# A change to a kernel

A Trainium2 kernel in Tile. Each change is traced through the code before it is run; then its result is given, and at the end why.

## The reference

~~~python
import math
import jax, jax.numpy as jnp
from jax import lax
import numpy as np
D_MODEL = 2048
BATCH = 1
SEQ = 256
DEPTH = 1
N_HEADS = 16
QK_NOPE_DIM = 128
ROPE_DIM = 64
V_HEAD_DIM = 128
Q_LORA_RANK = 512
KV_LORA_RANK = 512
MLA_WIDTH = N_HEADS * V_HEAD_DIM
CONV_WIDTH = D_MODEL
CONV_K = 3
ROPE_THETA = 10000.0
RMS_EPS = 1e-6
BLOCK_Q = 128
IN_SPLIT = [
    Q_LORA_RANK,
    KV_LORA_RANK,
    ROPE_DIM,
    MLA_WIDTH,
    CONV_WIDTH,
    CONV_WIDTH,
    CONV_WIDTH,
    CONV_WIDTH,
    D_MODEL,
    D_MODEL,
]
IN_TOTAL = sum(IN_SPLIT)
kernel_name = "hybrid_mla_shortconv_gated_merge"
def _rmsnorm(x, g):
    xf = x.astype(jnp.float32)
    r = lax.rsqrt(jnp.mean(xf * xf, axis=-1, keepdims=True) + RMS_EPS)
    return (xf * r * g.astype(jnp.float32)).astype(x.dtype)
def _rope_tables(positions):
    inv_freq = ROPE_THETA ** (-jnp.arange(0, ROPE_DIM, 2, dtype=jnp.float32) / ROPE_DIM)
    ang = positions.astype(jnp.float32)[..., None] * inv_freq
    return jnp.cos(ang), jnp.sin(ang)
def _apply_rope(x, cos, sin):
    xf = x.astype(jnp.float32)
    x1, x2 = jnp.split(xf, 2, axis=-1)
    out = jnp.concatenate([x1 * cos - x2 * sin, x1 * sin + x2 * cos], axis=-1)
    return out.astype(x.dtype)
def _causal_mla_attention(q_nope, q_rope, k_nope, k_rope, v):
    b, s, h, _ = q_nope.shape
    nb = s // BLOCK_Q
    scale = 1.0 / math.sqrt(QK_NOPE_DIM + ROPE_DIM)
    qn_blocks = q_nope.reshape(b, nb, BLOCK_Q, h, QK_NOPE_DIM).transpose(1, 0, 2, 3, 4)
    qr_blocks = q_rope.reshape(b, nb, BLOCK_Q, h, ROPE_DIM).transpose(1, 0, 2, 3, 4)
    key_pos = jnp.arange(s, dtype=jnp.int32)
    def one_block(args):
        qn, qr, blk = args
        sc = (jnp.einsum('bqhd,bkhd->bhqk', qn, k_nope)
              + jnp.einsum('bqhr,bkr->bhqk', qr, k_rope)).astype(jnp.float32) * scale
        q_pos = blk * BLOCK_Q + jnp.arange(BLOCK_Q, dtype=jnp.int32)
        mask = key_pos[None, :] <= q_pos[:, None]
        sc = jnp.where(mask[None, None], sc, -jnp.inf)
        p = jax.nn.softmax(sc, axis=-1).astype(v.dtype)
        return jnp.einsum('bhqk,bkhd->bqhd', p, v)
    out = lax.map(one_block, (qn_blocks, qr_blocks, jnp.arange(nb, dtype=jnp.int32)))
    return out.transpose(1, 0, 2, 3, 4).reshape(b, s, h, V_HEAD_DIM)
def setup_inputs(seed: int = 0) -> dict:
    key = jax.random.key(seed)
    ks = jax.random.split(key, 16)
    f32 = jnp.float32
    def w(k, shape, fan_in):
        return jax.random.normal(k, shape, f32) * (fan_in ** -0.5)
    def gain(k, n):
        return 1.0 + 0.02 * jax.random.normal(k, (n,), f32)
    x = jax.random.normal(ks[0], (BATCH, SEQ, D_MODEL), f32)
    start = jax.random.randint(ks[1], (BATCH, 1), 0, 1024, dtype=jnp.int32)
    positions = start + jnp.arange(SEQ, dtype=jnp.int32)[None, :]
    return {
        "x": x,
        "positions": positions,
        "pre_norm_g": gain(ks[2], D_MODEL),
        "w_in": w(ks[3], (D_MODEL, IN_TOTAL), D_MODEL),
        "q_a_norm_g": gain(ks[4], Q_LORA_RANK),
        "w_q_b": w(ks[5], (Q_LORA_RANK, N_HEADS * (QK_NOPE_DIM + ROPE_DIM)), Q_LORA_RANK),
        "kv_a_norm_g": gain(ks[6], KV_LORA_RANK),
        "w_kv_b": w(ks[7], (KV_LORA_RANK, N_HEADS * (QK_NOPE_DIM + V_HEAD_DIM)), KV_LORA_RANK),
        "conv_w": w(ks[8], (CONV_K, CONV_WIDTH), CONV_K),
        "w_o_mla": w(ks[9], (MLA_WIDTH, D_MODEL), MLA_WIDTH),
        "w_o_conv": w(ks[10], (CONV_WIDTH, D_MODEL), CONV_WIDTH),
        "w_out": w(ks[11], (D_MODEL, D_MODEL), D_MODEL),
        "post_norm_g": gain(ks[12], D_MODEL),
    }
def reference(x, positions, pre_norm_g, w_in, q_a_norm_g, w_q_b, kv_a_norm_g, w_kv_b,
              conv_w, w_o_mla, w_o_conv, w_out, post_norm_g):
    b, s, _ = x.shape
    cos, sin = _rope_tables(positions)
    for _layer in range(DEPTH):
        h = _rmsnorm(x, pre_norm_g)
        proj = jnp.einsum('bsd,de->bse', h, w_in)
        cuts = [int(c) for c in np.cumsum(IN_SPLIT)[:-1]]
        (q_a, c_kv, k_rope, z_mla, c_in, b_gate, c_gate, z_conv,
         g_mla, g_conv) = jnp.split(proj, cuts, axis=-1)
        q = jnp.einsum('bsr,re->bse', _rmsnorm(q_a, q_a_norm_g), w_q_b)
        q = q.reshape(b, s, N_HEADS, QK_NOPE_DIM + ROPE_DIM)
        q_nope, q_rope = q[..., :QK_NOPE_DIM], q[..., QK_NOPE_DIM:]
        kv = jnp.einsum('bsr,re->bse', _rmsnorm(c_kv, kv_a_norm_g), w_kv_b)
        kv = kv.reshape(b, s, N_HEADS, QK_NOPE_DIM + V_HEAD_DIM)
        k_nope, v = kv[..., :QK_NOPE_DIM], kv[..., QK_NOPE_DIM:]
        q_rope = _apply_rope(q_rope, cos[:, :, None, :], sin[:, :, None, :])
        k_rope = _apply_rope(k_rope, cos, sin)
        attn = _causal_mla_attention(q_nope, q_rope, k_nope, k_rope, v)
        attn = attn.reshape(b, s, MLA_WIDTH) * jax.nn.silu(z_mla)
        y_mla = jnp.einsum('bse,ed->bsd', attn, w_o_mla)
        u = c_gate * c_in
        u_pad = jnp.pad(u, ((0, 0), (CONV_K - 1, 0), (0, 0)))
        conv = sum(conv_w[k] * u_pad[:, k:k + s] for k in range(CONV_K))
        y_conv = jnp.einsum('bse,ed->bsd', b_gate * conv * jax.nn.silu(z_conv), w_o_conv)
        merged = jax.nn.sigmoid(g_mla) * y_mla + jax.nn.sigmoid(g_conv) * y_conv
        out = jnp.einsum('bsd,de->bse', merged, w_out)
        x = x + _rmsnorm(out, post_norm_g)
    return x
_drawn_inputs = setup_inputs
def setup_inputs(seed=0):
    import zlib
    import numpy as np
    out = dict(_drawn_inputs(seed))
    spreads = {}
    factors = {'q_a_norm_g': 8.0, 'kv_a_norm_g': 8.0, 'post_norm_g': 4.103}
    for name, (base, spread) in spreads.items():
        noise = np.random.default_rng([zlib.crc32(name.encode()), seed]).standard_normal(out[name].shape)
        drawn = base * np.exp(spread * noise) if base else spread * noise
        out[name] = __import__('jax').numpy.asarray(drawn.astype(out[name].dtype))
    for name, factor in factors.items():
        out[name] = (out[name] * factor).astype(out[name].dtype)
    return out
~~~

## The kernel

This version passes the check below. Parts that the changes do not touch are left out, as marked.

~~~python
import math
from contextlib import ExitStack
import numpy as np
import concourse.bass as bass
import concourse.tile as tile
from concourse import mybir
from concourse._compat import with_exitstack
from concourse.masks import make_causal_mask, make_identity
F32 = mybir.dt.float32
F32R = mybir.dt.float32r
I32 = mybir.dt.int32
AF = mybir.ActivationFunctionType
ALU = mybir.AluOpType
PSUM = bass.MemoryType.PSUM
P = 128
S = 256
NT = S // P
D = 2048
KD = D // P
H = 16
# ... lines 21 to 23 left out
R = 512
KR = R // P
HG = 2
NG = H // HG
HV = 4
NV = H // HV
# ... lines 30 to 32 left out
UNIT = 2048
LINE = 32
HALF = UNIT // 2
SQ = S // 4
XW = S + R
PV = {}
# ... lines 39 to 49 left out
def _parts_exact(bits, n):
# ... lines 51 to 53 left out
    for _ in range(n):
# ... lines 55 to 57 left out
        out.append(float(c))
# ... lines 59 to 65 left out
def tile_layer(ctx: ExitStack, tc: tile.TileContext, xw, w0, xb, x, pos, pvec, post_g, wc, wz, wcv, wkr, wqk, wqr, wv, cwr, wsq, xf, out):
# ... lines 67 to 77 left out
    wpool = ctx.enter_context(tc.tile_pool(name="wpool", bufs=1))
    psum = ctx.enter_context(tc.tile_pool(name="psum", bufs=1, space=PSUM))
    dram = ctx.enter_context(tc.tile_pool(name="dram", bufs=1, space=bass.MemoryType.DRAM))
    plan = []
    def add(ap, width=UNIT):
        plan.append((ap, width))
        return len(plan) - 1
    u_qa = [add(xw[i - 3] if i > 2 else None, 2 * XW) for i in range(KD // 2)]
    u_ckv = [add(wc[k]) for k in range(4)]
    u_kr = add(wkr, HALF)
    u_gate, u_head, u_grp = [[0] * 4 for _ in range(NV)], [[0] * 4 for _ in range(H)], {}
    made = {h: [] for h in range(H)}
    for h in range(H):
        g, second = divmod(h, HG)
        if g + 1 < NG:
            made[h].append(("a" if second else "r", g + 1))
    first = [("a", 0), ("r", 0), ("v", 0)]
    order = []
    for h in range(H):
# ... lines 97 to 99 left out
            order += [("z", 4 * (h // HV) + 3)]
        order += (first if h == 0 else []) + [(h, 0), (h, 1), (h, 2)] + made[h] + [(h, 3)]
    for i, j in order:
        if i == "z":
            u_gate[j // 4][j % 4] = add(wz[j // 4, j % 4])
        elif i in ("a", "r", "v"):
# ... lines 106 to 111 stand in the diff
            u_d[c][n][k] = add(wsq[n, c, k])
    out_order = [(0, 0), (0, 1), (1, 0), (1, 1), (0, 2), (1, 2), (0, 3), (1, 3)]
# ... lines 114 to 120 stand in the diff
        if t is None:
            t = wpool.tile([P, UNIT], F32, name=f"raw{i}", tag="raw", bufs=3)
        if i == 0:
            pieces = [(S, XW, w0), (XW, 2 * XW, xb[0])]
        elif i in (1, 2):
            pieces = [(j * XW, (j + 1) * XW, xb[2 * i - 1 + j]) for j in range(2)]
        else:
# ... lines 128 to 134 stand in the diff
            tc.keep_in_program_order(nc.sync.dma_start(out=tables_pi, in_=pos))
        if i == u_ckv[1]:
            tc.keep_in_program_order(nc.sync.dma_start(out=x_tok, in_=x))
    def split_unit(i):
        t, w = raws.pop(i), plan[i][1]
        parts = []
        if i == u_kr:
            t = t[:, :w].rearrange("p (k c) -> p k c", k=KD)
            for h in range(2):
                both = wpool.tile([P, HALF], F32R, name=f"whi{i}_{h}", tag="whi", bufs=5)
                both = both[:, :].rearrange("p (k j c) -> p k j c", k=KD // 2, j=2)
                ks = slice(h * KD // 2, (h + 1) * KD // 2)
                split_act(both[:, :, 0], both[:, :, 1], t[:, ks])
                parts.append(both.rearrange("p k j c -> p k (j c)"))
            splits[i] = parts
            return
        if i <= u_qa[-1]:
            hi, lo = (wpool.tile([P, HALF], F32R, name=f"{o}{i}", tag=o, bufs=5) for o in ("whi", "wlo"))
            for j in range(2):
                k, o = 2 * i + j, j * XW
                src = x_first if k == 0 else t[:, o : o + S]
                split_scaled(x_both, src, k)
                split_act(hi[:, j * R : (j + 1) * R], lo[:, j * R : (j + 1) * R], t[:, o + S : o + XW], True)
            splits[i] = [(hi, lo)]
            return
        for h in range(0, w, HALF):
            n = min(HALF, w - h)
            if u_out[3, 0] <= i < u_out[3, 3]:
                both = spool.tile([P, 2, HALF], F32R, name=f"whl{i}_{h}", tag=LAST[len(last_parts)], bufs=1)
                last_parts.append(both)
                hi, lo = both[:, 0, :], both[:, 1, :]
            else:
                hi = wpool.tile([P, HALF], F32R, name=f"whi{i}_{h}", tag="whi", bufs=5)
                lo = wpool.tile([P, HALF], F32R, name=f"wlo{i}_{h}", tag="wlo", bufs=5)
            split_act(hi[:, :n], lo[:, :n], t[:, h : h + n], i == u_head[0][1], i in (u_grp["r", 0], u_grp["v", 0], u_head[0][0]))
            parts.append((hi, lo))
        splits[i] = parts
    def ahead(i, raw=3, split=1):
        while done["raw"] < min(i + raw, done["end"]):
            load_raw(done["raw"])
            done["raw"] += 1
        while done["split"] < min(i + 1 + split, done["end"]):
            while done["raw"] <= done["split"]:
                load_raw(done["raw"])
                done["raw"] += 1
            split_unit(done["split"])
            done["split"] += 1
    def take(i):
        ahead(i)
        return pieces(splits.pop(i))
    def pieces(parts):
        def piece(j, n):
            o = j * n
            h, o = o // HALF, o % HALF
            return parts[h][0][:, o : o + n], parts[h][1][:, o : o + n]
        return piece
    def bank(name, tag="mm", bufs=4):
        return psum.tile([P, 512], F32, name=name, tag=tag, bufs=bufs)
    def product(ps, a, b, first, last, **kw):
        (ah, al), (bh, bl) = a, b
        matmul(ps, ah, bh, start=first, stop=False, **kw)
        matmul(ps, ah, bl, start=False, stop=False, **kw)
        matmul(ps, al, bh, start=False, stop=last, **kw)
    def first_parts(blocks):
        for ps, w, both, first, _ in blocks:
            matmul(ps[:, :], w[0], both, start=first, stop=False)
    def second_parts(blocks):
        for ps, w, both, _, last in blocks:
            matmul(ps[:, :S], w[1], both[:, :S], start=False, stop=last)
    def split_act(hi, lo, src, keep=False, later=False):
        a = nc.scalar.activation(hi, src, AF.Copy)
        b = nc.vector.tensor_tensor(lo, src, hi.bitcast(F32), op=ALU.subtract)
# ... lines 207 to 213 left out
    def col(name, k=0):
        o, _ = PV[name]
# ... lines 216 to 225 left out
    for _ in range(8):
# ... lines 227 to 236 left out
    def both_tile(n, i):
        return hp.tile([P, 4, 2 * S], F32R, name=f"{n}_both{i}", tag=f"both{i}", bufs=1)
    class Both:
        def __init__(self, n):
            self.tiles = [both_tile(n, i) for i in range(4)]
# ... lines 242 to 273 left out
    def turned(src, via, n, far=None, queue=nc.gpsimd):
# ... lines 275 to 277 left out
        if far is None:
            far = dram.tile([P, P * n], F32, name="far", tag=f"far{n}", bufs=4)[:, :]
# ... lines 280 to 304 left out
        for t, (src, junk) in enumerate(chunks):
# ... lines 306 to 313 left out
    def input_norm():
# ... lines 315 to 319 left out
        rt = temp("r_turned", (P, LINE), bufs=1)
        temp("pad_n", (P, S - LINE), bufs=1)
        nc.vector.transpose(rt[:, :], r_both[:, :])
        far = dram.tile([NT, S // NT], F32, name="far_r")
# ... lines 324 to 337 left out
    for n, shape, bufs in (("qn_hi", (P, HG, S), 1), ("qn_lo", (P, HG, S), 1), ("kn", (P, 2, HG, S), 1), ("qr", (P, HG, S), 2)):
# ... lines 339 to 377 left out
        for dst, src in ((cos_t, n1), (sin_t, n2)):
# ... lines 379 to 388 left out
    def rope(src, dst, keep=False):
        a, b = temp("rp_a", bufs=1), temp("rp_b", bufs=1)
        first = nc.vector.tensor_tensor(a[:, :], src, cos_t[:, :], op=ALU.mult)
# ... lines 392 to 400 left out
        for i, ws, first, last in ((0, wh, True, False), (2, wh, False, False), (0, wl_, False, True)):
# ... lines 402 to 405 left out
    def latent_norm(name, pss, then=None):
# ... lines 407 to 415 left out
        far = dram.tile([P, NT * R], F32, name=f"far_{name}")
        for t in range(NT):
            nc.scalar.activation(f[:, t, :], pss[t][:, :], AF.Copy, scale=r[:, t : t + 1])
            go, _ = turned(f[:, t, :], temp("cw", (P, 512), bufs=2), 4, far[:, t * R : (t + 1) * R], nc.sync)
# ... lines 420 to 423 left out
    def latent_split(name, both, g):
        f = lat_f[name].rearrange("p t (i k x) -> p k t i x", i=4, k=KR)
        for k in range(KR):
            hi, lo = (both[:, k, o : o + S].rearrange("p (t i x) -> p t i x", t=NT, i=4) for o in (0, S))
# ... lines 428 to 434 left out
        ahead(u_qa[i], raw=3 + len(early), split=0)
# ... lines 436 to 467 left out
    def pair(name, shape, bufs=1):
# ... lines 469 to 522 left out
    def make(i, j, *more):
# ... lines 524 to 528 left out
    def scores(h):
# ... lines 530 to 533 left out
        mm = matmul
# ... lines 535 to 543 left out
    def softmax(h, sc, wide_sc, behind):
# ... lines 545 to 548 left out
        for dst, src in ((half, sc[:, P:S]), (wide_half, wide_sc[:, S:])):
            now = nc.scalar.activation(dst[:, :], src, AF.Copy)
            if behind:
                tc.keep_in_program_order(now)
        nc.vector.tensor_tensor(p[:, :P], sc[:, :P], half[:, :], op=ALU.add)
        nc.vector.tensor_tensor(p[:, :P], p[:, :P], mask[:, :P], op=ALU.add)
        nc.vector.tensor_tensor(p[:, P:], wide_sc[:, :S], wide_half[:, :], op=ALU.add)
        nc.vector.tensor_tensor(p[:, P:], p[:, P:], mask[:, P:], op=ALU.add)
        mx, sm, rs = temp("mx", (P, NT)), temp("sm", (P, NT)), temp("rs", (P, NT))
        nb = temp("nb", (P, NT))
        for t in range(NT):
            o = slice(t * P, (2 * t + 1) * P)
            nc.vector.reduce_max(mx[:, t : t + 1], p[:, o], axis=mybir.AxisListType.X)
        nc.vector.tensor_scalar(nb[:, :], mx[:, :], -SCALE, None, op0=ALU.mult)
        for t in range(NT):
            o = slice(t * P, (2 * t + 1) * P)
            nc.scalar.activation(
                p[:, o], p[:, o], AF.Exp, bias=nb[:, t : t + 1], scale=SCALE,
# ... lines 567 to 572 left out
        go, come = turned(p[:, :], temp("via", (P, 3 * P), bufs=1), 3)
        go()
        return p, lambda: come(p[:, :])
    def turn(p):
        pt = temp("pt", (P, 2, 3 * P), F32R, 1)
        hi, lo = (pt[:, j : j + 1, :].rearrange("p o (k q) -> p (o k) q", k=3) for j in range(2))
        split_act(quarters(hi), quarters(lo), by_rows(p[:, :], 3), True)
        return pt
    def values(h, pt):
# ... lines 582 to 585 left out
        both = o[:, :].rearrange("p (i q) -> p i q", i=2)
        mm = matmul
        mm(both, vv[0][:, 0, vs], pt[:, :, :S], start=True, stop=False)
        yield
        mm(o[:, :S], vv[1][:, 0, vs], pt[:, 0, :S], start=False, stop=False)
        mm(o[:, P:S], vv[1][:, 1, vs], pt[:, 0, S:], start=False, stop=False)
        mm(both[:, :, P:], vv[0][:, 1, vs], pt[:, :, S:], start=False, stop=True)
        at = at_t[:, h // HV, :, :].rearrange("p t (i k x) -> p t i k x", i=4, k=HV)[:, :, :, j, :]
        f = temp("f")
        whole(f[:, :], o)
        nc.vector.tensor_tensor(at, f[:, :].rearrange("p (t i x) -> p t i x", t=NT, i=4), at, op=ALU.mult)
        if j == HV - 1:
            g = h // HV
            tc.keep_in_program_order(
                nc.gpsimd.dma_start(out=far_at[g][:, :], in_=at_f[:, 4 * g : 4 * g + 4, :].rearrange("p k s -> p (k s)"))
            )
    at_t = at_f[:, :, :].rearrange("p (v t k) s -> p v t (k s)", v=NV, t=NT)
    far_at, far_cv, far_m = (
        [dram.tile([P, NT * 512], F32, name=f"far_{n}{g}") for g in range(4)] for n in ("at", "cv", "m")
# ... lines 605 to 612 left out
    def gates(v, i):
        if i == 0:
            z_ps["now"] = [bank(f"z{v}_{t}") for t in range(NT)]
        quarter(z_ps["now"], take(u_gate[v][i]), i)
    def gates_done(v):
        for t in range(NT):
            ps, g, r = z_ps["now"][t], at_t[:, v, t, :], r_col[:, t : t + 1]
            nc.scalar.activation(g, ps[:, :], AF.Sigmoid, scale=r)
            now = nc.vector.scalar_tensor_tensor(g, ps[:, :], r, g, op0=ALU.mult, op1=ALU.mult)
            if v == 0:
                tc.keep_in_program_order(now)
    def gates_turn(v, t):
        g = at_t[:, v, t, :]
        go, come = turned(g, temp("cw", (P, 512), bufs=2), 4)
        go()
        return lambda: come(g)
    cv_t = cv_f[:, :, :].rearrange("p (j t k) s -> p j t (k s)", j=4, t=NT)
    cv_ps = {}
    def channels(h, i):
        if i == 0:
# ... lines 633 to 638 stand in the diff
            ps, r = cv_ps["now"][t], r_col[:, t : t + 1]
            w, u = cv_w[:, t, :], cv_t[:, j, t, :]
            if n == 0:
                nc.scalar.activation(u, ps[:, :], AF.Copy, scale=r)
            elif n == 1:
                nc.vector.scalar_tensor_tensor(u, ps[:, :], r, u, op0=ALU.mult, op1=ALU.mult)
            elif n == 2:
# ... lines 646 to 651 left out
    def channels_join(j, t):
# ... lines 653 to 655 left out
        go, _ = turned(u, via, 4, far_cv[j][:, 512 * t : 512 * (t + 1)])
        go()
        return lambda: None
    def taps(j, t):
        u, parts = cv_t[:, j, t, :], []
        def bring(dst, src):
            tc.keep_in_program_order(nc.gpsimd.dma_start(out=dst, in_=src))
        for d in (1, 2):
# ... lines 664 to 669 left out
            parts.append(m[:, :])
# ... lines 671 to 674 left out
        def join(dst, a, b, op):
            tc.keep_in_program_order(nc.vector.tensor_tensor(dst, a, b, op=op))
# ... lines 677 to 680 left out
        join(parts[0], parts[0], parts[1], ALU.add)
# ... lines 682 to 684 left out
        join(u, u, parts[0], ALU.add)
        yield
    cv_w = bp.tile([P, NT, 512], F32, name="cv_w")
    KH = KD // 2
    FORMS = ("11", "5", "6", "7", "22", "3", "12")
    far_form = {n: dram.tile([P, KH * 2 * P], F32, name=f"far_form{n}") for n in FORMS}
    def make_forms():
        kq = KH // 2
        for c in range(2):
# ... lines 694 to 700 left out
            for i in range(2):
                for k in range(kq):
                    x = area[:, i, k, :]
                    nc.vector.scalar_tensor_tensor(
                        x, x, col("pre_g", KH * i + kq * c + k), r_x[:, :], op0=ALU.mult, op1=ALU.mult
# ... lines 706 to 709 left out
            u, w, f7, f3 = (
# ... lines 711 to 714 left out
            def part(n, src, sign=1.0):
                f = early_pool.tile([P, kq, 2, P], F32R, name=f"form{n}_{c}", tag="form", bufs=2)
                hi, lo = f[:, :, 0, :], f[:, :, 1, :]
                nc.scalar.activation(hi, src, AF.Copy, scale=sign)
                if sign == 1.0:
                    nc.vector.tensor_tensor(lo, src, hi.bitcast(F32), op=ALU.subtract)
                else:
                    nc.vector.scalar_tensor_tensor(lo, src, sign, hi.bitcast(F32), op0=ALU.mult, op1=ALU.subtract)
# ... lines 723 to 728 left out
            todo = (
                ("11", a11, 1.0, None), ("22", a22, 1.0, None), ("12", a12, 1.0, (u, a22, a21, ALU.subtract)),
                ("5", u, 1.0, (w, u, a11, ALU.add)), ("6", w, -1.0, (f7, a11, a21, ALU.subtract)),
                ("7", f7, 1.0, (f3, w, a12, ALU.subtract)), ("3", f3, 1.0, None),
            )
            for n, src, sign, following in todo:
                go = part(n, src, sign)
                if following:
                    tt(*following)
                yield
# ... lines 739 to 745 stand in the diff
                out=form[n][:, :, :, :].rearrange("p k j c -> p (k j c)").bitcast(F32), in_=far_form[n][:, :]
            )
        )
    form_steps = make_forms()
    tap, coming, ps_by_head = None, [], {}
    def arrive():
        coming.pop(0)()
    def score(h, later=False):
        made_here = scores(h)
        def rest():
            ps_by_head[h], come = made_here(later)
            coming.append(come)
        return rest if later else rest()
    for h in range(H):
        v, at = divmod(h, HV)
        if h == H - 2:
# ... lines 762 to 769 stand in the diff
                if v == 0 and i == 0:
                    ckv_come()
                elif v == 0 and i == 1:
                    key_rope()
                elif v == 0 and i == 2:
                    latent_split("qa", qa, "q_g")
                elif v and i == 0:
                    arrive()
                elif v and i == 1:
                    pt = turn(ps_by_head.pop(h - 1))
                    next(tap)
                elif v and i == 2:
                    o = values(h - 1, pt)
                    next(o)
                    finish_all(make("v", v))
# ... lines 785 to 793 left out
        if h == 0:
            ahead(u_grp["r", 0])
            for i in first:
                finish_all(make(*i))
        if at == 2:
# ... lines 799 to 802 left out
        if at in (1, 3) and h < H - 1:
            arrive()
        if at == 0:
            coming.append(gates_turn(v, 0))
        channels(h, 1)
        if at == 0:
            arrive()
            coming.append(gates_turn(v, 1))
        else:
            pt = turn(ps_by_head.pop(h - 1))
        if h == H - 2:
            score(h + 1)
        if at == 2 or h == H - 1:
            next(tap)
        if at == 2:
            arrive()
        if 0 < h < 8:
            next(form_steps)
        channels(h, 2)
# ... lines 822 to 829 stand in the diff
        for g in steps:
            next(g)
        if not at:
            arrive()
            if v:
                coming.append(channels_join(v - 1, 0))
        ahead_by_one = at in (0, 2) and h < H - 2
# ... lines 837 to 839 left out
        if h == H - 1:
            pt = turn(ps_by_head.pop(h))
# ... lines 842 to 844 left out
        if at == 2 or h == H - 1:
            next(tap)
        while len(coming) > ahead_by_one and h < H - 1:
            arrive()
        if h == H - 1:
            finish_all(values(h, pt))
        if at == 3:
            coming.append(channels_join(v, 1))
        if at == 1:
            tap = taps(v, 1)
            next(tap)
        elif at == 3 and h + 1 < H or h == H - 2:
            tap = taps(v, 0)
            next(tap)
    coming.append(channels_join(3, 0))
    while coming:
        arrive()
    bstack.close()
    fstack.close()
# ... lines 864 to 880 stand in the diff
        return wides.tile([P, 512], F32, name=name, tag=tag, bufs=bufs)
    kept = {}
    def keep(key, t):
        kept[key] = dram.tile([P, 512], F32, name="kept_" + "_".join(map(str, key)))
        queue = nc.gpsimd if key[0] == "m" else nc.scalar
        tc.keep_in_program_order(queue.dma_start(out=kept[key][:, :], in_=t[:, :]))
    def again(key, t):
        tc.keep_in_program_order(nc.gpsimd.dma_start(out=t[:, :], in_=kept[key][:, :]))
    seq, pending, now = [], {}, [0]
    def later(n, fn):
        pending.setdefault(now[0] + n, []).append(fn)
    def unit(load=None, split=None, mm=None, after=None):
        seq.append([load, split, mm, after])
    def plain(i, pss, both, kk, after=None):
        def load():
            if done["raw"] <= i:
                load_raw(i)
                done["raw"] += 1
        def split():
            if done["split"] <= i:
                split_unit(i)
                done["split"] += 1
            return pieces(splits.pop(i))
        def mm(w):
            if kk == 0:
                pss.extend(bank(f"sq{i}_{t}") for t in range(NT))
            for t in range(NT):
                for k4 in range(4):
                    a = [both(4 * kk + k4)[:, o + t * P : o + (t + 1) * P] for o in (0, S)]
                    product(pss[t][:, :], a, w(k4, 512), kk == 0 and k4 == 0, kk == 3 and k4 == 3)
        unit(load, split, mm, after)
    def block(c, n, both, afters, last):
        pss = []
        out = []
        for kk in range(4):
# ... lines 916 to 925 stand in the diff
        def split():
            for i in range(len(far)):
                for t in range(NT):
                    o = i * 1024 + t * 512
                    split_turned(box[0][:, o : o + 512], both[first + i], t)
        return [load, split, None, None]
    def split_turned(src, both, t):
        ts, lo = slice(t * P, (t + 1) * P), slice(t * P + S, (t + 1) * P + S)
        split_act(quarters(both[:, :, ts]), quarters(both[:, :, lo]), by_rows(src, 4))
# ... lines 935 to 939 left out
    def branch_block(c, both, n, combine):
        sums_of[n, c] = []
        def last(pss):
            for t in range(NT):
                sums_of[n, c].append(pss[t])
                meet((n, c), t, combine)
        return block(c, n, lambda k: both[k // 4][:, k % 4, :], {}, last)
# ... lines 947 to 952 left out
    def fetch():
        if wanted:
            c, t = wanted.pop(0)
            fetched[c, t] = wide(f"m{c}_{t}", "y", 2)
            again(("m", c, t), fetched[c, t])
    def merge(nc_, t):
        n, c = nc_
        g, m = gate_of[n, c, t], fetched.pop((c, t))
        nc.vector.tensor_tensor(g[:, :], sums_of[n, c][t][:, :], g[:, :], op=ALU.mult)
        nc.vector.tensor_tensor(m[:, :], m[:, :], g[:, :], op=ALU.add)
        go, _ = turned(m[:, :], g[:, :], 4, far_m[c][:, 512 * t : 512 * (t + 1)])
        go()
        fetch()
    sums_of, gate_of = {}, {}
    def paired(i, n, c, combine):
# ... lines 968 to 993 stand in the diff
            tag, bufs = {"X": ("st", 1), "Z": ("cv", 2), "Y": ("o", 1)}[b]
            def go(w):
                if first and u == 0:
                    banks[b] = bank(f"s{b}{i}", tag=tag, bufs=bufs)
                for k4 in range(4):
                    k = 4 * u + k4
                    a = (form[f][:, k, 0, :], form[f][:, k, 1, :])
                    more = {} if first else {"skip_group_check": True}
                    product(banks[b][:, :], a, w(k4, 512), first and k == 0, k == KH - 1, **more)
            return go
        def copy(name, b):
            res[name] = wide(f"s{name}{i}", name)
            nc.scalar.activation(res[name][:, :], banks[b][:, :], AF.Copy)
        def plus(name, b):
            nc.vector.tensor_tensor(res[name][:, :], res[name][:, :], banks[b][:, :], op=ALU.add)
        def gate(name, b, t, sign, src=None):
            g = res[name]
            nc.scalar.activation(g[:, :], (g if src is None else src)[:, :], AF.Sigmoid, scale=sign)
            gate_of[n + 2, c + b, t] = g
            meet((n + 2, c + b), t, combine)
        def done_c():
            copy("c", "X")
            later(1, lambda: plus("c", "Z"))
            later(2, lambda: gate("c", 1, 1, -1.0))
        def done_x():
            res["d"] = wide(f"sd{i}", "d")
            gate("d", 0, 1, 1.0, banks["X"])
        def done_z():
            plus("b", "Z")
            later(1, lambda: gate("b", 1, 0, -1.0))
        def done_y():
# ... lines 1025 to 1100 stand in the diff
        fetch()
# ... lines 1102 to 1121 stand in the diff
        now[0] = j
        while j + 3 - (done["split"] - u_out[0, 0]) > len(seq) and done["split"] < u_out[0, 0] + 2:
            split_unit(done["split"])
            done["split"] += 1
        w = ready.pop(j)
        if seq[j][2]:
            seq[j][2](w)
        for fn in pending.pop(j, []):
# ... lines 1130 to 1138 stand in the diff
            k = 4 * kk + k4
            m = m_b[kk]
            product(ps[:, :], (m[:, k4, ts], m[:, k4, t * P + S : (t + 1) * P + S]), w(k4, 512), k == 0, k == KD - 1)
    def out_products(pss, w, kk):
        for t in range(NT):
            out_product(pss[t], t, w, kk)
    pss = [[bank(f"out{c}_{t}") for t in range(NT)] for c in range(2)]
    for i, (c, kk) in enumerate(out_order[:4]):
# ... lines 1147 to 1152 stand in the diff
    xr = op.tile([P, NT, D], F32, name="xr")
# ... lines 1154 to 1160 stand in the diff
        nc.scalar.activation(junk[:, :], ps[:, :], AF.Square, accum_out=ssq[:, t, c : c + 1])
        if c == 3 and t:
            return ps
        og_now = nc.vector.tensor_tensor(og[:, t, cs], ps[:, :], gb[:, cs], op=ALU.mult)
        if c == 3:
            tc.keep_in_program_order(og_now)
    last = []
# ... lines 1168 to 1172 left out
    def normed(t, a, b, rr):
        cs = slice(a, b)
        r = nc.vector.scalar_tensor_tensor(
            og[:, t, cs], og[:, t, cs], rr[:, 0:1], xr[:, t, cs], op0=ALU.mult, op1=ALU.add
        )
        tc.keep_in_program_order(r)
    def store(t, a, b, src):
        tc.keep_in_program_order(nc.sync.dma_start(out=out[t * P : (t + 1) * P, a:b], in_=src))
# ... lines 1181 to 1185 left out
    def finish_by_two(t, ps):
        fins = [bank(f"fin{i}", tag=tag, bufs=1)[:, :S] for i, tag in enumerate(("st", "o"))]
        cuts = [(512 + S * i, 512 + S * (i + 1)) for i in range(2)]
        for fin, (a, b) in zip(fins, cuts):
            matmul(fin, ident[:, :], xr[:, t, a:b], start=True, stop=False)
# ... lines 1191 to 1194 left out
        for i, (fin, (a, b)) in enumerate(zip(fins, cuts)):
# ... lines 1196 to 1202 left out
        store(t, 512, 1024, o[:, :])
        normed(t, 1536, 2048, rr)
        store(t, 1536, 2048, og[:, t, cs])
    for i, (c, kk) in enumerate(out_order[4:6]):
        w = take(u_out[c, kk])
# ... lines 1208 to 1213 stand in the diff
        for kk in range(4) if c == 2 else (3,):
            out_products(pss[c], take(u_out[c, kk]), kk)
        for t in range(NT):
            out_block(c, t, pss[c][t])
    nc.vector.reduce_sum(part[:, :], ssq[:, :, :3], axis=mybir.AxisListType.X)
    nc.vector.tensor_scalar(part[:, :], part[:, :], 1.0 / D, EPS, op0=ALU.mult, op1=ALU.add)
    pss = [bank(f"out3_{t}") for t in range(NT)]
    for t in range(NT):
        for kk in range(4):
            if t == 0:
                last.append(take(u_out[3, kk]))
            out_product(pss[t], t, last[kk], kk)
# ... lines 1226 to 1234 left out
def kernel(x, positions, pre_norm_g, w_in, q_a_norm_g, w_q_b, kv_a_norm_g, w_kv_b,
# ... lines 1236 to 1247 left out
    wq = w_q_b.reshape(R, H, DN + DR)
    wkv = w_kv_b.reshape(R, H, DN + DV)
# ... lines 1250 to 1261 left out
    for name, (o, n) in PV.items():
# ... lines 1263 to 1265 left out
    arrays = {
# ... lines 1267 to 1270 left out
        "pos": np.repeat(arr(positions).reshape(4, SQ), 32, axis=0),
        "pvec": np.concatenate([pv, np.zeros((P, -PV_N % LINE), np.float32), xt[0]], axis=1),
        "post_g": arr(post_norm_g).reshape(1, D),
        "wc": c_kv.reshape(4, 4, P, R).transpose(0, 2, 1, 3).reshape(4, P, UNIT),
        "wz": z.reshape(4, 4, P, 4, 512).transpose(3, 0, 2, 1, 4).reshape(4, 4, P, UNIT),
        "wcv": np.stack([
            w.reshape(4, 4, P, 4, 512).transpose(3, 0, 2, 1, 4).reshape(4, 4, P, UNIT)
            for w in (c_g, c_in, b_g, z_c)
        ], axis=1).reshape(H, 4, P, UNIT),
# ... lines 1280 to 1284 left out
        "wsq": np.stack([
            w.reshape(4, 4, P, 4, 512).transpose(3, 0, 2, 1, 4).reshape(4, 4, P, UNIT)
            for w in (g_m, g_c, w_o_mla, w_o_conv, w_out)
        ]),
        "xf": xt.reshape(2, KD // 2, P, S).transpose(0, 2, 1, 3).reshape(2, P, UNIT),
# ... lines 1290 to 1292 left out
    for name, a in arrays.items():
        ins[f"{name}_dram"] = a
        args.append(
            nc.dram_tensor(f"{name}_dram", a.shape, mybir.dt.from_np(a.dtype), kind="ExternalInput").ap()
        )
    args.append(nc.dram_tensor("out_dram", (S, D), F32, kind="ExternalOutput").ap())
# ... lines 1299 to 1302 left out
~~~

## The check

Each version is built for the chip and then run in the instruction-level simulator with its race detector on. The run must end, and the outputs must be finite and agree with the reference within bounds. A version can fail by a data race, a semaphore race, a deadlock, NaN or inf, wrong values, a read of memory that it has not written, or a refusal by the build. The simulator fills memory that was never written with NaN and refuses most reads of bytes that still belong to an earlier tile. Tile gives a tile its slot at its first write; tiles of one tag take their slots in the order in which the code first writes them, while other ready work may be reordered; a deadlock over slots is found when the kernel is built.

## Change 1, to the kernel above

~~~diff
--- before.py
+++ after.py
@@ -106,6 +106,7 @@
             u_grp[i, j] = add({"a": wqk, "r": wqr, "v": wv}[i][j], R if i == "r" else UNIT)
         else:
             u_head[i][j] = add(wcv[i, j])
+    u_first = [add(wsq[0, 0, k]) for k in range(2)]
     u_d = [[[None] * 4 for n in range(4)] for c in range(4)]
     for n, c in [(n, c) for n in (2, 3) for c in range(4)]:
         for k in range(4):
@@ -114,7 +115,7 @@
     out_order += [(c, k) for c in (2, 3) for k in range(4)]
     u_out = {ck: add(wsq[4, ck[0], ck[1]]) for ck in out_order}
     raws, splits, early = {}, {}, {}
-    done = {"raw": 0, "split": 0, "end": u_d[0][2][0]}
+    done = {"raw": 0, "split": 0, "end": u_first[1] + 1}
     def load_raw(i):
         ap, w = plan[i]
         t = early.get(i)
@@ -128,7 +129,7 @@
             pieces = [(0, w, ap)]
         for a, b, piece in pieces:
             d = nc.sync.dma_start(out=t[:, a:b], in_=piece)
-            if i >= u_d[0][2][0]:
+            if i >= u_first[0]:
                 tc.keep_in_program_order(d)
         raws[i] = t
         if i == u_qa[5]:
@@ -633,6 +634,8 @@
             cv_ps["now"] = [bank(f"cv{h}_{t}", tag="cv", bufs=2) for t in range(NT)]
         quarter(cv_ps["now"], take(u_head[h][i]), i)
         if i == 3:
+            if h == H - 1:
+                ahead(u_first[0])
             channels_done(*divmod(h, 4))
     def channels_done(j, n):
         for t in range(NT):
@@ -739,7 +742,7 @@
                 go()
         while True:
             yield
-    form = {}
+    form, sums = {}, {}
     def bring_form(n):
         tc.keep_in_program_order(
             nc.sync.dma_start(
@@ -762,8 +765,9 @@
             estack.close()
             lstack.close()
             fleft = main.enter_context(tc.tile_pool(name="fleft", bufs=1, reuse_waits="tile"))
-            for n in ("11", "5"):
-                form[n] = fleft.tile([P, KH, 2, P], F32R, name=f"form_{n}", tag=f"f{n}", bufs=1)
+            form["11"] = fleft.tile([P, KH, 2, P], F32R, name="form_11", tag="f11", bufs=1)
+            for u in range(2):
+                early[u_first[u]] = sums["rt", u] = fleft.tile([P, UNIT], F32, name=f"first_rt{u}", tag=f"rt{u}", bufs=1)
         if at == 0:
             for i in range(4):
                 gates(v, i)
@@ -822,8 +826,8 @@
         if h < 8:
             next(form_steps)
             next(form_steps)
-        if h >= H - 2:
-            bring_form(("11", "5")[h - (H - 2)])
+        if h == H - 2:
+            bring_form("11")
         steps = [make(*i, *([at == 3] if i[0] == "a" else [])) for i in made[h]]
         if at:
             steps.append(values(h - 1, pt))
@@ -864,17 +868,21 @@
     right = ctx.enter_context(ExitStack())
     wides = right.enter_context(tc.tile_pool(name="wides", bufs=1, side="right", reuse_waits="tile"))
     spool = right.enter_context(tc.tile_pool(name="spool", bufs=1, side="right", reuse_waits="tile"))
-    LAST = ("rt1", "rb0", "rb1", "rc0", "rc1", "f6")
+    LAST = ("f5", "f6", "rb0", "rc0", "rc1", "rb1")
     last_parts = []
     def form_tile(pool, n):
         return pool.tile([P, KH, 2, P], F32R, name=f"form_{n}", tag=f"f{n}", bufs=1)
-    def sum_tile(name, tag):
-        pool = fleft if tag == "rt0" else spool
-        return pool.tile([P, UNIT], F32, name=name, tag=tag, bufs=1)
-    sums = {tag: sum_tile(f"first_{tag}", tag) for tag in ("rt0", "rt1", "rb0", "rb1")}
+    def sum_tile(name, tag, u):
+        pool = fleft if tag == "rt" else spool
+        return pool.tile([P, UNIT], F32, name=name, tag=f"{tag}{u}", bufs=1)
+    def first_sums(tag):
+        for u in range(2):
+            sums[tag, u] = sum_tile(f"first_{tag}{u}", tag, u)
+    form["5"] = form_tile(spool, "5")
+    first_sums("rb")
     for n in ("3", "12"):
         form[n] = form_tile(spool, n)
-    sums.update({tag: sum_tile(f"first_{tag}", tag) for tag in ("rc0", "rc1")})
+    first_sums("rc")
     for n in ("6", "7", "22"):
         form[n] = form_tile(spool, n)
     def wide(name, tag, bufs=1):
@@ -916,10 +924,14 @@
             plain(u_d[c][n][kk], pss, both, kk, (lambda: last(pss)) if kk == 3 else afters.get(kk))
             out.append(seq.pop())
         return out
-    def turned_unit(far, both, first, queue=nc.sync):
+    def turned_unit(far, both, first, tag=None, queue=nc.sync):
         box = []
         def load():
-            t = wpool.tile([P, UNIT], F32, name=f"turned{len(seq)}_{first}", tag="raw", bufs=3)
+            name = f"turned{len(seq)}_{both.name}{first}"
+            if tag:
+                t = spool.tile([P, UNIT], F32, name=name, tag=tag, bufs=1)
+            else:
+                t = wpool.tile([P, UNIT], F32, name=name, tag="raw", bufs=3)
             for i, f in enumerate(far):
                 tc.keep_in_program_order(queue.dma_start(out=t[:, i * 1024 : (i + 1) * 1024], in_=f[:, :]))
             box.append(t)
@@ -968,26 +980,28 @@
         banks, raw, res = {}, {}, {}
         def load(b, k, tag):
             def go():
-                t = sums.pop(tag) if tag in sums else sum_tile(f"b{i}_{b}_{k}", tag)
+                t = sums.pop((tag, k % 2)) if (tag, k % 2) in sums else sum_tile(f"b{i}_{b}_{k}", tag, k % 2)
                 tc.keep_in_program_order(nc.sync.dma_start(out=t[:, :], in_=wsq[n, c + b, k]))
                 raw[b, k] = t
             return go
-        def split(name, src, plus):
+        def add_by_transfer(dst, b, k):
+            tc.keep_in_program_order(nc.gpsimd.dma_start(out=dst[:, :], in_=wsq[n, c + b, k], accum_op=ALU.add))
+        def split(name, u, src, plus, then):
             def go():
+                if i == 0 and name == "Q1":
+                    raw[src] = sums.pop(("rt", u))
+                    return pieces(splits.pop(u_first[u]))
                 t = raw[src]
-                if plus and name[:2] != "V7":
+                if plus:
                     nc.vector.tensor_tensor(t[:, :], t[:, :], raw[plus][:, :], op=ALU.add)
-                if name[:2] == "V5":
-                    k = plus[1]
-                    tc.keep_in_program_order(
-                        nc.gpsimd.dma_start(out=raw[1, k][:, :], in_=wsq[n, c + 1, 2 + k], accum_op=ALU.add)
-                    )
                 out = []
                 for h in range(2):
-                    hi = wpool.tile([P, HALF], F32R, name=f"shi{i}_{name}_{h}", tag="whi", bufs=5)
-                    lo = wpool.tile([P, HALF], F32R, name=f"slo{i}_{name}_{h}", tag="wlo", bufs=5)
+                    hi = wpool.tile([P, HALF], F32R, name=f"shi{i}_{name}{u}_{h}", tag="whi", bufs=5)
+                    lo = wpool.tile([P, HALF], F32R, name=f"slo{i}_{name}{u}_{h}", tag="wlo", bufs=5)
                     split_act(hi[:, :], lo[:, :], t[:, h * HALF : (h + 1) * HALF])
                     out.append((hi, lo))
+                if then:
+                    add_by_transfer(raw[then[0], u], then[1], 2 + u)
                 return pieces(out)
             return go
         def mm(b, f, u, first, last):
@@ -1025,76 +1039,65 @@
             plus("a", "Y")
             later(1, lambda: gate("a", 0, 0, 1.0))
         items = [
-            ("Q1", (0, 0), "rt", None, "11", "X", True, False, lambda: copy("a", "X")),
-            ("V5", (0, 0), None, (1, 0), "5", "Z", True, False, None),
-            ("V6", (0, 0), None, (1, 2), "6", "X", False, False, lambda: copy("b", "X")),
-            ("V7", (1, 0), None, (1, 2), "7", "X", False, False, done_c),
-            ("V4", (0, 0), None, (0, 2), "22", "X", False, True, done_x),
+            ("Q1", (0, 0), None, None, "11", "X", True, False, lambda: copy("a", "X")),
+            ("V5", (0, 0), (1, 0), (1, 1), "5", "Z", True, False, None),
+            ("V6", (0, 0), (1, 2), (0, 0), "6", "X", False, False, lambda: copy("b", "X")),
+            ("V7", (1, 0), None, None, "7", "X", False, False, done_c),
             ("V3", (1, 2), None, None, "3", "Z", False, True, done_z),
+            ("V4", (0, 0), None, None, "22", "X", False, True, done_x),
             ("Q2", (0, 2), None, None, "12", "Y", True, True, done_y),
         ]
-        loads = {"Q1": ((0, 0), "rt"), "V5": ((1, 0), "rb"), "V6": ((1, 2), "rc"), "V4": ((0, 2), "rb")}
         out = {}
-        for name, (nb, k), _, p, f, b, first, last, after in items:
-            us = []
-            for u in range(2):
-                ld = None
-                if name in loads:
-                    (ln, lk), tag = loads[name]
-                    ld = load(ln, lk + u, f"{tag}{u}")
-                us.append([
-                    ld, split(f"{name}{u}", (nb, k + u), p and (p[0], p[1] + u)), mm(b, f, u, first, last),
-                    after if u else None,
-                ])
-            out[name] = us
+        for name, (nb, k), p, then, f, b, first, last, after in items:
+            out[name] = [
+                [
+                    None,
+                    split(name, u, (nb, k + u), p and (p[0], p[1] + u), then and ((1 if name == "V5" else 0), then[0] if name == "V6" else 1)),
+                    mm(b, f, u, first, last), after if u else None,
+                ]
+                for u in range(2)
+            ]
+        out["load"] = load
         return out
+    ORDER = ("Q1", "V5", "V6", "V7", "V3", "V4", "Q2")
     def interleave(s, after):
-        for name in ("Q1", "V5", "V6", "V7", "V4", "V3", "Q2"):
+        for name in ORDER:
             seq.extend(s[name])
             seq.extend(after.get(name, []))
     class Late(list):
-        def __init__(self, make):
+        def __init__(self, name, make):
             list.__init__(self, [None] * 4)
-            self.make = make
+            self.name, self.make = name, make
         def __getitem__(self, i):
             if list.__getitem__(self, i) is None:
                 self[i] = self.make(i)
             return list.__getitem__(self, i)
     make_identity(nc, ident[:, :])
-    at_b, cv_b = (Late(lambda i, n=n: both_tile(n, i)) for n in ("at", "cv"))
-    at_u = [turned_unit(far_at[i : i + 1], at_b, i) for i in range(4)]
-    cv_u = [turned_unit(far_cv[i : i + 1], cv_b, i) for i in range(4)]
+    at_b, cv_b = (Late(n, lambda i, n=n: both_tile(n, i)) for n in ("at", "cv"))
+    at_u = [turned_unit(far_at[a:b], at_b, a) for a, b in ((0, 2), (2, 3), (3, 4))]
+    cv_u = [turned_unit(far_cv[a:b], cv_b, a) for a, b in ((0, 2), (2, 4))]
     p = [branch_block(c, at_b, 2, weigh) for c in range(4)]
     v = [branch_block(c, cv_b, 3, merge) for c in range(4)]
     s0, s1, s2, s3 = (paired(i, *a) for i, a in enumerate(((0, 0, weigh), (0, 2, weigh), (1, 0, merge), (1, 2, merge))))
-    def with_form(u, n):
-        old = u[0]
-        u[0] = lambda: (old and old(), bring_form(n))
-    for u, n in ((s0["V6"][0], "6"), (s0["V6"][1], "7"), (p[1][0], "22"), (s0["V4"][0], "3"), (s0["V4"][1], "12")):
-        with_form(u, n)
+    M_TAGS = ("f7", "f3", "f22", "f12")
+    m_b = Late("m", lambda i: spool.tile([P, 4, 2 * S], F32R, name=f"m_both{i}", tag=M_TAGS[i], bufs=1))
+    m_load = [turned_unit(far_m[a:b], m_b, a, tag, nc.gpsimd) for a, b, tag in ((0, 2, "rc0"), (2, 3, "rc1"), (3, 4, "rb1"))]
     interleave(s0, {
-        "Q1": at_u[:1] + p[0][:1] + at_u[1:2] + p[0][1:2] + at_u[2:3] + p[0][2:3], "V5": at_u[3:] + p[0][3:],
-        "V6": p[1][:1], "V7": p[1][1:2], "V4": p[1][2:3], "Q2": p[1][3:],
+        "Q1": at_u[:1] + p[0][:2], "V5": at_u[1:2] + p[0][2:3] + at_u[2:3] + p[0][3:],
+        "V6": p[1][:1], "V7": p[1][1:2], "V3": p[1][2:3], "V4": p[1][3:],
     })
-    interleave(s1, {"Q1": p[2][:2], "V5": p[2][2:3], "V6": p[2][3:], "V7": p[3][:2], "V3": p[3][2:3], "Q2": p[3][3:]})
+    interleave(s1, {"Q1": p[2][:2], "V5": p[2][2:], "V7": p[3][:1], "V3": p[3][1:2], "V4": p[3][2:3], "Q2": p[3][3:]})
     interleave(s2, {
-        "Q1": cv_u[:1] + v[0][:1] + cv_u[1:2] + v[0][1:2], "V5": cv_u[2:3] + v[0][2:3], "V6": cv_u[3:] + v[0][3:],
-        "V7": v[1][:2], "V3": v[1][2:3], "Q2": v[1][3:],
+        "Q1": cv_u[:1] + v[0][:2], "V5": cv_u[1:] + v[0][2:], "V7": v[1][:1], "V3": v[1][1:2], "V4": v[1][2:3], "Q2": v[1][3:],
     })
-    M_TAGS = ("f7", "f22", "f3", "f12")
-    m_b = Late(lambda i: spool.tile([P, 4, 2 * S], F32R, name=f"m_both{i}", tag=M_TAGS[i], bufs=1))
-    m_load = [turned_unit(far_m[c : c + 1], m_b, c, nc.gpsimd) for c in range(3)]
-    interleave(s3, {
-        "Q1": v[2][:2], "V5": v[2][2:3], "V6": v[2][3:], "V7": v[3][:1], "V3": v[3][1:2],
-    })
+    interleave(s3, {"Q1": v[2][:2], "V5": v[2][2:], "V7": v[3][:1], "V3": v[3][1:2]})
     seq.extend(v[3][2:])
     def also(u, fn):
         old = u[3]
         u[3] = lambda: (old and old(), fn())
-    for (l, m) in ((s3["V5"][1], 0), (s3["V6"][1], 1), (v[3][2], 2)):
-        also(l, m_load[m][0])
-    for (l, m) in ((s3["V4"][0], 0), (v[3][1], 1), (v[3][3], 2)):
-        also(l, m_load[m][1])
+    for u, m in ((s3["V7"][1], 0), (v[3][2], 1)):
+        also(u, m_load[m][0])
+    also(s3["V4"][1], m_load[0][1])
     def first_fetches(order):
         wanted.extend(order)
         fetch()
@@ -1102,20 +1105,38 @@
     also(s2["V6"][1], lambda: first_fetches([(0, 1), (0, 0), (1, 0), (1, 1)]))
     also(s3["V6"][1], lambda: first_fetches([(2, 1), (2, 0), (3, 0), (3, 1)]))
     done["end"] = len(plan)
-    nl = ns = 0
+    pos = {id(u): i for i, u in enumerate(seq)}
+    at_split = lambda u: max(0, pos[id(u)] - 2)
+    raw_units = [u for u in seq if u[0]]
+    loads = []
+    for i, u in enumerate(raw_units):
+        loads.append((at_split(u), at_split(raw_units[i - 3]) + 1 if i > 2 else -1, u[0]))
+    for i in range(len(raw_units), len(raw_units) + 3):
+        loads.append((len(seq) + i, at_split(raw_units[i - 3]) + 1, lambda: (load_raw(done["raw"]), done.update(raw=done["raw"] + 1))))
+    sets = (s0, s1, s2, s3)
+    AHEAD = 8
+    for i, q in enumerate(sets):
+        for name, b, k, tag, freed in (
+            ("Q1", 0, 0, "rt", "V4"), ("V5", 1, 0, "rb", "Q2"), ("V6", 1, 2, "rc", "V3"), ("Q2", 0, 2, "rb", "V7"),
+        ):
+            for u in range(2):
+                if i == 0 and name == "Q1":
+                    continue
+                need = at_split(q[name][u])
+                by = q if name == "Q2" else sets[i - 1] if i else None
+                free = at_split(by[freed][u]) + 1 if by else -1
+                loads.append((need, max(free, need - AHEAD), q["load"](b, k + u, tag)))
+    for name, n in (("V5", "5"), ("V6", "6"), ("V7", "7"), ("V3", "3"), ("V4", "22"), ("Q2", "12")):
+        need = pos[id(s0[name][0])]
+        loads.append((need - 1, need - AHEAD, lambda n=n: bring_form(n)))
+    loads.sort(key=lambda l: (max(l[1], -1), l[0]))
+    ns = 0
     ready = {}
-    for j in range(len(seq)):
-        while nl < len(seq):
-            if sum(1 for q in seq[j + 1 : nl + 1] if q[0]) > 4:
-                break
-            if seq[nl][0]:
-                seq[nl][0]()
-            nl += 1
-        if nl == len(seq):
-            left = sum(1 for q in seq[j + 1 :] if q[0])
-            while left + done["raw"] - u_out[0, 0] < 3:
-                load_raw(done["raw"])
-                done["raw"] += 1
+    for j in range(-1, len(seq)):
+        while loads and loads[0][1] <= j:
+            loads.pop(0)[2]()
+        if j < 0:
+            continue
         while ns < min(j + 3, len(seq)):
             ready[ns] = seq[ns][1]()
             ns += 1
@@ -1130,9 +1151,11 @@
             fn()
         if seq[j][3]:
             seq[j][3]()
+    for l in loads:
+        l[2]()
     assert not pending
     assert not wanted and not fetched
-    last_m = turned_unit(far_m[3:4], m_b, 3, nc.gpsimd)
+    last_m = m_load[2]
     def out_product(ps, t, w, kk):
         ts = slice(t * P, (t + 1) * P)
         for k4 in range(4):
@@ -1147,6 +1170,8 @@
         w = take(u_out[c, kk])
         if i == 0:
             last_m[0]()
+        elif i == 2:
+            m_load[1][1]()
         out_products(pss[c], w, kk)
     main.close()
     op = ctx.enter_context(tc.tile_pool(name="op", bufs=1))
@@ -1154,7 +1179,6 @@
     og = op.tile([P, NT, D], F32, name="og")
     gb = op.tile([P, D], F32, name="gb")
     nc.scalar.dma_start(out=gb[:, :], in_=post_g.to_broadcast([P, D]))
-    nc.scalar.dma_start(out=xr[:, :, :], in_=x)
     def out_block(c, t, ps):
         cs = slice(512 * c, 512 * c + 512)
         junk = op.tile([P, 512], F32, name=f"junk{c}_{t}", tag="junk", bufs=2)
@@ -1208,6 +1232,7 @@
         if i == 0:
             last_m[1]()
         out_products(pss[c], w, kk)
+    nc.scalar.dma_start(out=xr[:, :, :], in_=x)
     for c in range(3):
         if c == 2:
             pss.append([bank(f"out{c}_{t}") for t in range(NT)])
~~~

### Trace

1. Hunks in order:
   - `u_first` adds two plan units for `wsq[0,0,0..1]`; `done["end"]` and the in-order threshold move to them.
   - `channels` at h=15, i=3 calls `ahead(u_first[0])`.
   - `sums` is created earlier. `fleft` holds f11, rt0, rt1, and f5 moves to `spool`.
   - Form 5 leaves h=15; LAST tags are permuted.
   - `turned_unit` gains `tag`.
   - `split` gains a second accumulating transfer, and V3 now precedes V4.
   - The units of at/cv/m are regrouped, with M_TAGS following.
   - A sorted `loads` list with explicit free and need points replaces the old loader.
   - The tail splits m[2] at i=2 and m[3] at the first (0,2) unit; the xr load is later.

2. Does each new early tile exist before its load? Unit `u_head[15][3]` directly precedes `u_first[0]`, and made[14] and made[15] are empty. `ahead` loads up to i+2, so `u_first[0]` is first loaded at `take(u_head[15][2])`. The `early` entries are set at the top of h=14. `load_raw` takes `early.get(i)`, whose [P, UNIT] shape matches. `split_unit` then fills two whi and two wlo halves per unit: for the two units, four of five slots of each tag. The slot shortage for the second unit is met by `u_head[15][3]`, whose `quarter` matmuls are emitted before `ahead`. No printed code between there and Q1 allocates whi. In s0, Q1 pops `splits` and puts the rt tile in `raw[0,u]`, so V5 has its source, already written from `wsq[0,0,u]`.

3. Space: a form tile is 8·2·128·4 = 8192 bytes, a sum tile is 2048·4 = 8192. `fleft` keeps three such tags in total (f11, f5, rt0 before; f11, rt0, rt1 now), and `spool` keeps ten. The third `fleft` tile is used earlier than before. The sizes of the closed `estack` and `lstack` are in left-out lines, so no sum is possible.

4. Are the seven products still right? V5 forms B00+B10 in `raw[0,u]`. Its `then` becomes (1,1), so `raw[1,u]` gains `wsq[n,c+1,2+u]`, as before. V6 adds raw[1,2+u]; its `then` is (0,0), a non-empty tuple and therefore true, giving `add_by_transfer(raw[0,u], 0, 2+u)`. V4 then reads the same sum that the old DVE add of (0,2) formed. The transfer follows `split_act` in the text and writes tiles that Tile tracks. Accumulation from `nc.gpsimd` is the engine the Trainium skill's DMA page requires. Source and destination are both F32, so no cast enters.

5. V3 now accumulates into Z before V4. Could `plus("c","Z")` see V3's part? V7[1] sits at q and `later(1)` runs at q+1, after that unit's matmul. Each interleave puts exactly one block unit after V7 (p[1][1], p[3][0], v[1][0], v[3][0]), so V3[0] is at q+2. Z still holds V5 alone when read. `copy("c","X")` runs at V7[1], before V4 adds to X. `plus("b","Z")` runs after V3[1], with "b" copied at V6.

6. Positions in s0: Q1 0–1, at_u0 2, p00–p01 3–4, V5 5–6, at_u1 7, p02 8, at_u2 9, p03 10, V6 11–12, p10 13, V7 14–15, p11 16, V3 17–18, p12 19, V4 20–21, Q2 22–23, p13 24. At j=-1, at_u0, p00, p01, the V5 loads and form 5 are issued. A split at position k runs at j=k-2. The fourth raw load (at_u1) is freed at 1 and needed at 5. V6's rc loads come from j=1, needed at 9. Form 6 is issued at 3 for position 11; form 12 at 14 for 22. The at_b pieces 0 and 1 come from one unit before p00; 2 and 3 before p02 and p03.

7. Slots of sums across sets: rt is freed by V4, rb by V7 for Q2 and by Q2 for the next V5, rc by V3. These are the last readers of `raw[0,u]`, `raw[1,u]`, `raw[0,2+u]` and `raw[1,2+u]`. The free point is one past that split, so each new tile of a tag is written after its predecessor's last read has been emitted. In s0 the prebuilt rb and rc tiles are popped first. A middle trip, s1's Q1, finds rt already popped and makes a new `fleft` tile.

8. Could three units in flight exhaust five whi slots? Units j, j+1, j+2 need six, so the last half waits for matmul j. That matmul depends on its own split, its form, and banks released by instructions emitted earlier. The new gpsimd transfer comes after the split, but matmul j reads nothing from it. No cycle is visible.

9. Merge order against fetch order in s2: gate d gives (0,1) at V4[1]; gate a gives (0,0) at Q2[1]+1, the slot of v[1][3], before its `after`; then (1,0), (1,1). This equals `[(0, 1), (0, 0), (1, 0), (1, 1)]`. In s3, (2,1) at V4[1], (2,0) at v[3][2], then (3,0), (3,1) at v[3][3]. The asserts hold. The mm banks: p[0]'s pair is released by p[1][3], before p[2] starts in s1.

10. Is `far_m` written before `m_load` reads? Unit 0 loads blocks 0 and 1 at V7[1] of s3, after all of s2. Its tag rc0 was last read by V3[0]'s split, two ahead at that very j and emitted before `after`. Unit 1 loads block 2 at v[3][2]: pending functions run first, so (2,0)'s merge is emitted before the load. Block 3 is loaded after the loop, into rb1 whose Q2[1] split is past. The m_b tiles 0 and 1 take f7 and f3 after V4[1], with V7 and V3 matmuls emitted. Tile 2 (f22) is split at i=2 and first read at (0,2); tile 3 (f12) at the same point and first read at (0,3).

11. The tail: the last seven seq places put v[3][1] at L-7, v[3][2] at L-2, v[3][3] at L-1. The three u_out loads are freed at L-8, L-3, L-2; their splits start at L-2 and L-1, so each is loaded in time. LAST tags are written from u_out[3,0] on, after all m splits. cv_b shares both{i} with at_b: cv_u0's split falls one trip after p[3][3]. The xr load precedes its first reader, `normed` or `finish_by_two`.

12. Name clash: `pos = {id(u): ...}` rebinds the parameter used in `load_raw`, but that use is at `u_qa[5]`, long past. `both.name` exists because all three are `Late`.

13. No fault follows from the printed lines. The riskiest new access is the V6 transfer into the live rt tile, closed by V4 being its next reader and by the free point after V4. The left-out space of `fleft` at h=14 and a slot cycle remain small risks. The forecast is that the version passes.

Verdict before the run: it passes the check (chance of passing: 80 in 100).

### Result

The version passed the check.

## Why change 1 passed

A near version produced NaN or inf:

~~~text
NonfiniteError: far_m2_650 has 65536 nan elements, 50%
~~~

From that version to this one:

~~~diff
--- before.py
+++ after.py
@@ -1091,6 +1091,6 @@
         "Q1": cv_u[:1] + v[0][:2], "V5": cv_u[1:] + v[0][2:], "V7": v[1][:1], "V3": v[1][1:2], "V4": v[1][2:3], "Q2": v[1][3:],
     })
-    interleave(s3, {"Q1": v[2][:2], "V5": v[2][2:], "V7": v[3][:1], "V3": v[3][1:2], "V4": v[3][2:3]})
-    seq.extend(v[3][3:])
+    interleave(s3, {"Q1": v[2][:2], "V5": v[2][2:], "V7": v[3][:1], "V3": v[3][1:2]})
+    seq.extend(v[3][2:])
     def also(u, fn):
         old = u[3]
@@ -1098,6 +1098,5 @@
     for u, m in ((s3["V7"][1], 0), (v[3][2], 1)):
         also(u, m_load[m][0])
-    for u, m in ((s3["V4"][1], 0), (v[3][3], 1)):
-        also(u, m_load[m][1])
+    also(s3["V4"][1], m_load[0][1])
     def first_fetches(order):
         wanted.extend(order)
@@ -1172,4 +1171,6 @@
         if i == 0:
             last_m[0]()
+        elif i == 2:
+            m_load[1][1]()
         out_products(pss[c], w, kk)
     main.close()
~~~

The place most easily broken was the load of `far_m[2]` by `m_load[1][0]`, attached after `v[3][2]`. That buffer has two halves, 512 columns each, written by `merge` for (2,1) and (2,0). The first comes with `done_x` at V4[1]. The second hangs on `done_y`, whose `later(1, lambda: gate("a", 0, 0, 1.0))` fires one unit after Q2[1].

In the passing version `seq.extend(v[3][2:])` puts `v[3][2]` exactly there. The loop runs `for fn in pending.pop(j, [])` before `seq[j][3]()`, so the second half's transfer is issued before the load, and Tile orders the read after it.

The near version had `"V4": v[3][2:3]`, so `v[3][2]` stood between V4[1] and Q2[0]. The load was issued three units before the merge of (2,0). Tile orders a read only after writes issued earlier in the code, so half of the buffer was still unwritten when the load read it: 128 · 512 = 65536 of 131072 elements, the message's 50%. The name `far_m2_650` fits `far_m[2]`. The repair also moved the split of that tile, from `v[3][3]` to `elif i == 2`, still ahead of its first use at (0,2).

The deciding rule comes from the code and the message.

On a chip. No chip run of this version is shown, and a pass in the simulator leaves that open.

The trace in hindsight. Step 10 decided it: "pending functions run first, so (2,0)'s merge is emitted before the load" is the protection the near version lacked.

Step 6 is false in "Q2 22–23, p13 24": `"V4": p[1][3:]` puts p13 at 22 and Q2 at 23–24. Hence "form 12 at 14 for 22" is 15 for 23.

Step 9 is false in "p[0]'s pair is released by p[1][3]": gate a of block (0,0) fires at 25, after p13 at 22, though still before p[2][0] at 27.

Two smaller slips change nothing. Step 10's "tile 3 (f12) at the same point" is wrong if it means i=2: `last_m[1]()` splits tile 3 at the first (0,2) unit, as step 1 says. Step 1's "LAST tags are permuted" leaves out that `"f5"` also replaces `"rt1"`.

The pass settles the doubts on slots and on `fleft` space at h=14. Step 3 rested on left-out pool sizes; steps 2 and 9 partly on left-out lines.

To carry over. When units of a software-pipelined list are reordered, recompute for each load attached to a unit the trip at which every half of its buffer is written, deferred `later(n)` callbacks included, and check that the load is issued after the last of them.
